# A change to a kernel

A Trainium2 kernel in raw Bass. Each change is traced through the code before it is run; then its result is given, and at the end why.

## The inputs

From the reference program:

~~~python
D_MODEL = 1024
BATCH = 1
SEQ = 512
DEPTH = 2
GRID_W = 64
CTX_LEN = 256
HEAD_DIM = 64
NA_HEADS = 4
NA_WIN_R = 8
NA_WIN_C = 16
NA_QCB = 16
NA_BAND = 32
FNET_GROUPS = 4
FNET_GROUP_DIM = 64
SWA_HEADS = 4
SWA_KV_HEADS = 2
SWA_WINDOW = 128
SWA_BLOCK = 128
HGRN_HEADS = 4
HGRN_DK = 64
HGRN_DV = 64
HGRN_CHUNK = 64
ROPE_THETA = 10000.0
EPS = 1e-6
W_A = NA_HEADS * HEAD_DIM
W_B = FNET_GROUPS * FNET_GROUP_DIM
W_C = SWA_HEADS * HEAD_DIM
W_C_KV = SWA_KV_HEADS * HEAD_DIM
W_DK = HGRN_HEADS * HGRN_DK
W_DV = HGRN_HEADS * HGRN_DV
D_MIX = W_A + W_B + W_C + W_DV
IN_SPLITS = (W_A, W_A, W_A, W_B, W_C, W_C_KV, W_C_KV, W_DK, W_DK, W_DK, W_DV, W_DV)
D_IN = sum(IN_SPLITS)
D_FF = -(-8 * D_MODEL // (3 * 256)) * 256
kernel_name = "hybrid_natten_fnet_swa_hgrn2_dit"
F32 = jnp.float32
_drawn_inputs = setup_inputs
def setup_inputs(seed: int = 0) -> dict:
    key = jax.random.key(seed)
    ks = jax.random.split(key, 20)
    nrm = lambda k, shape, s: jax.random.normal(k, shape, F32) * s
    return {
        'x': nrm(ks[0], (BATCH, SEQ, D_MODEL), 1.0),
        'c': nrm(ks[1], (BATCH, D_MODEL), 1.0),
        'ctx': nrm(ks[2], (BATCH, CTX_LEN, D_MODEL), 1.0),
        'c_ctx': nrm(ks[3], (D_MODEL,), 1.0),
        'w_ada': nrm(ks[4], (DEPTH, D_MODEL, 6 * D_MODEL), 0.5 * D_MODEL ** -0.5),
        'b_ada': nrm(ks[5], (DEPTH, 6 * D_MODEL), 0.02),
        'g_pre_mix': 1.0 + nrm(ks[6], (DEPTH, D_MODEL), 0.1),
        'g_post_mix': 1.0 + nrm(ks[7], (DEPTH, D_MODEL), 0.1),
        'g_pre_ffn': 1.0 + nrm(ks[8], (DEPTH, D_MODEL), 0.1),
        'g_post_ffn': 1.0 + nrm(ks[9], (DEPTH, D_MODEL), 0.1),
        'w_in': nrm(ks[10], (DEPTH, D_MODEL, D_IN), D_MODEL ** -0.5),
        'w_out': nrm(ks[11], (DEPTH, D_MIX, D_MODEL), D_MIX ** -0.5),
        'na_rpb': nrm(ks[12], (DEPTH, NA_HEADS, 2 * NA_WIN_R - 1, 2 * NA_WIN_C - 1), 0.2),
        'w_fnet': nrm(ks[13], (DEPTH, W_B, W_B), W_B ** -0.5),
        'swa_sink': nrm(ks[14], (DEPTH, SWA_HEADS), 1.0),
        'hgrn_lb_logits': nrm(ks[15], (2, DEPTH, W_DK), 1.0),
        'hgrn_norm_g': 1.0 + nrm(ks[16], (DEPTH, W_DV), 0.1),
        'w_ffn_in': nrm(ks[17], (DEPTH, D_MODEL, 2 * D_FF), D_MODEL ** -0.5),
        'w_ffn_out': nrm(ks[18], (DEPTH, D_FF, D_MODEL), D_FF ** -0.5),
    }
def setup_inputs(seed=0):
    import zlib
    import numpy as np
    out = dict(_drawn_inputs(seed))
    spreads = {}
    factors = {'na_rpb': 8.0, 'swa_sink': 8.0, 'hgrn_lb_logits': 3.341}
    for name, (base, spread) in spreads.items():
        noise = np.random.default_rng([zlib.crc32(name.encode()), seed]).standard_normal(out[name].shape)
        drawn = base * np.exp(spread * noise) if base else spread * noise
        out[name] = __import__('jax').numpy.asarray(drawn.astype(out[name].dtype))
    for name, factor in factors.items():
        out[name] = (out[name] * factor).astype(out[name].dtype)
    return out
~~~

## The kernel

This version passes the check below. Parts that the changes do not touch are left out, as marked.

~~~python
from contextlib import ExitStack
import numpy as np
import concourse.bass as bass
from concourse import mybir
from concourse.alu_op_type import AluOpType as ALU
ACT = mybir.ActivationFunctionType
AX_X = mybir.AxisListType.X
F32 = mybir.dt.float32
F32R = mybir.dt.float32r
U8 = mybir.dt.uint8
P = 128
D = 1024
NC = D // P
LAT, CTX = 512, 256
TOK = LAT + CTX
# ... lines 16 to 23 left out
N_PROJ, N_PROJ_CTX = 22, 12
ADA_ORDER = tuple(range(12)) + tuple(range(16, 40)) + tuple(range(12, 16))
PROJ_ORDER = (tuple(range(FF, QA)) + tuple(range(QD, N_PROJ)) + tuple(range(FF)) + tuple(range(QS, QD))
              + tuple(range(QA, QS)))
N_ALONE = 8
PAIRS_ALONE, PAIRS_BETWEEN, QUARTERS_AT = 8, 4, 12
FFN_CHUNKS = (8, 8, 6)
RING = 3
N_OUT = NC
# ... lines 33 to 38 stand in the diff
BAND = 32
BAND0 = (0, 8, 24, 32)
LEVELS = 7
ROOT_TABLES = "natural_log_exp_and_others"
KEYS = 640
STREAMS = ((0, LAT, 0), (LAT, TOK, 1))
# ... lines 45 to 48 left out
def tile_counts(layer):
    g = layer * 49
    at = {"proj": g}
# ... lines 52 to 54 left out
    for p, kc in enumerate(FFN_CHUNKS):
# ... lines 56 to 65 left out
STEP_AT = (0, 7, 10, 14, 16, 19) + tuple(19 + 3 * n for n in range(1, 13)) + \
    (57, 58, 60, 61, 63, 64, 66, 67, 70, 72, 75, 77) + (80, 84, 86, 88, 90, 93, 96)
N_STEPS = len(STEP_AT)
def steps_after(l):
    w = [block_width(l, blk) for blk in PROJ_ORDER[N_ALONE:]]
    total, past, given = NC * sum(w), 0, 0
    table = [[0] * NC for _ in PROJ_ORDER]
# ... lines 73 to 92 left out
def hybrid_kernel(nc, xT, cvec, wstream, adaT, badaT, gT, rpb, wf, sink, lbT, hgT, dftL, dftC, dftD, rotm,
                  rope, swamask, namask, lvmask, sqc, out):
    with ExitStack() as ctx:
        def sem(name):
            return ctx.enter_context(nc.semaphore(name))
# ... lines 98 to 102 left out
        def at(name, shape, dt, base, off=0):
            return nc.alloc_sbuf_tensor_at(name, shape, dt, offset=base + off)
        CH = TOK * 4
        r_x, r_h, r_big, r_f = region(NC * CH), region(2 * NC * CH), region(N_PROJ * CH), region(NC * CH)
        r_w, r_ada, r_cb = region(3 * 2 * D * 4), region(2 * D * 4), region(2 * D * 4)
# ... lines 108 to 110 left out
        h_hi = at("h_hi", [P, NC, TOK], F32R, r_h)
        h_lo = at("h_lo", [P, NC, TOK], F32R, r_h, NC * CH)
# ... lines 113 to 116 left out
        sq = at("sq", [P, 2, TOK], F32, r_big, 16 * CH)
        tmp = at("tmp", [P, 2, TOK], F32, r_big, 18 * CH)
        lnms = at("lnms", [P, TOK], F32, r_big, 20 * CH)
        rstd = at("rstd", [P, TOK], F32, r_big, 21 * CH)
        f_t = at("f_t", [P, NC, TOK], F32, r_f)
        raw = at("raw", [P, RING, D], F32, r_w)
        w_lo = at("w_lo", [P, RING, NC, P], F32R, r_w)
# ... lines 124 to 129 stand in the diff
            n = int(np.prod(shape[1:])) * (4 if dt == F32 else 1)
            small_top[0] += (n + 31) // 32 * 32
            assert small_top[0] <= 5700
            return at(name, shape, dt, r_sm, small_top[0] - (n + 31) // 32 * 32)
        consts = small("consts", [P, 3, P])
# ... lines 135 to 140 stand in the diff
        col_sc = small("col_sc", [P, NC, 2])
        col_gs = small("col_gs", [P, NC, 2])
        col_gg = small("col_gg", [P, NC, 2])
        eps_c = small("eps_c", [P, 1])
        sinks = small("sinks", [P, DEPTH, 4])
        sink8 = small("sink8", [P, DEPTH, 4])
        lbc = small("lbc", [P, 2, DEPTH, 2])
        lb = small("lb", [P, 2, 2])
        lb1 = small("lb1", [P, 2, 2])
        lbt = small("lbt", [P, 2, 2, 2])
        hgain = small("hgain", [P, DEPTH, 2])
        mx = small("mx", [P, 2, 2])
        nb = small("nb", [P, 3, 2])
        sums = small("sums", [P, 3, 2])
        rinv = small("rinv", [P, 3, 2])
        hmask = small("hmask", [P, LEVELS - 1, HD], U8)
        ident64 = small("ident64", [P, HD])
# ... lines 158 to 164 left out
        s_sb = at("s_sb", [P, 3, 2, 656], F32, r_h)
        pt_sb = at("pt_sb", [P, 2, 2 * KEYS], F32, r_h, 15744)
        na_b = at("na_b", [P, 9, 256], F32, u_at, FF * CH + 8704)
        na_v = at("na_v", [P, 2, 2, 256], F32, r_f, 2 * CH + 2048)
        na_r = at("na_r", [P, 2, 1024], F32, u_at, FF * CH)
        na_m = at("na_m", [P, 4, BAND], F32, u_at, FF * CH + 8192)
        na_q = at("na_q", [P, 2, 2, P], F32, r_f, 4 * CH)
        na_vs = at("na_vs", [P, 2, 2, 256], F32, r_f, 4 * CH + 2048)
        na_vc = at("na_vc", [P, 2, 256], F32, r_f, 2 * CH)
        sw_m = at("sw_m", [P, 3, 640], F32, r_h, 25984)
# ... lines 175 to 180 left out
        hk_l = pair("hk", lambda l: [P, 2, TOK], lambda p: (r_x, 2 * p * CH), lambda p: (r_f, 2 * p * CH))
        ha_l = pair("ha", lambda l: [P, 2, TOK], lambda p: (r_x, (4 + 2 * p) * CH), lambda p: (r_f, (4 + 2 * p) * CH))
        hq_l = pair("hq", lambda l: [P, 2, (TOK, LAT)[l]], lambda p: (r_f, 2 * p * CH), lambda p: (r_cb, 4096 * p))
        hs_l = pair("hs", lambda l: [P, (TOK, LAT)[l]], lambda p: (r_f, (6 + p) * CH), lambda p: (r_ada, 2048 * p))
        hd_l = pair("hd", lambda l: [P, 2, (TOK, LAT)[l] // 2], lambda p: (r_f, (4 + p) * CH),
                    lambda p: (r_ada, 4096 + 2048 * p))
        ho_l = pair("ho", lambda l: [P, (TOK, LAT)[l]], lambda p: (r_f, (4 + p) * CH), lambda p: (r_ada, 4096 + 2048 * p))
        hst_l = pair("hst", lambda l: [P, 2, 6, P], lambda p: ((r_f, 4 * CH), (u_at, QD * CH))[p],
                     lambda p: ((r_ada, 0), (u_at, QD * CH))[p])
        hkt_l = hk_l
        hms_l = [at(f"hms{l}", [P, TOK], F32, *((r_x, 4 * CH), (r_f, 4 * CH))[l]) for l in range(DEPTH)]
        hv = [at(f"hv{p}", [P, 6, P], F32, u_at, (IV + p) * CH) for p in range(2)]
        hatt = [at(f"hatt{p}", [P, 2, TOK], F32, u_at, (FF + 2 * p) * CH) for p in range(2)]
        ada_junk = at("ada_junk", [P, D], F32, u_at, UB * CH)
        hmask_f = at("hmask_f", [P, 2 * LEVELS, P], F32, r_f)
        psum = ctx.enter_context(nc.psum_tensor("psum", [P, 4096], F32))
        ps = [psum[:, 1024 * i:1024 * i + 1024] for i in range(4)]
# ... lines 198 to 200 left out
        raw_ld = [sem(f"raw_loaded{u}") for u in range(RING)]
        w_hi_done, w_lo_done = sem("w_hi_done"), sem("w_lo_done")
        blk_done = sem("block_product_done")
        bank_free = [sem(f"block_bank_free{u}") for u in range(2)]
        hid_hi_done, hid_lo_done = sem("hid_hi_done"), sem("hid_lo_done")
        ada_ld = [sem(f"ada_loaded{u}") for u in range(2)]
        ada_done, ada_copied = sem("ada_products_done"), sem("ada_copied")
# ... lines 208 to 213 stand in the diff
        sq_sum = sem("squares_summed")
        ada_0_ld = [sem(f"ada_first_loaded{k}") for k in range(ADA_FIRST)]
        ada_0_done = sem("ada_first_done")
        sq_ready, sq_used = sem("squares_ready"), sem("squares_used")
        rstd_ready = sem("rstd_ready")
        scaled = sem("scaled_ready")
        hhi_ready, hlo_ready = sem("h_hi_ready"), sem("h_lo_ready")
        x_upd, pn_m = sem("x_updated"), sem("post_norm_scaled")
        mix_done = sem("mixer_done")
        fn_ld, fn_a, fn_abe = sem("fnet_loaded"), sem("fnet_channels"), sem("fnet_channels_copied")
        fn_t, fn_te, fn_o = sem("fnet_tokens"), sem("fnet_tokens_folded"), sem("fnet_out")
        fn_s, fn_sc = sem("fnet_sine_sums"), sem("fnet_sine_sums_copied")
        at_ld, rope_ld = sem("swa_masks_loaded"), sem("rope_tables_loaded")
        na_ld = [sem(f"na_bias_loaded{u}") for u in range(2)]
        na_mask = sem("na_mask_loaded")
        na_bias, na_st = sem("na_bias_ready"), sem("na_block_staged")
        at_pre, at_pre_c = sem("attention_v_transposed"), sem("attention_v_copied")
        rope_p, rope_d = sem("rope_rotated"), sem("rope_done")
        at_s, at_m, at_n, at_p = sem("scores"), sem("score_max"), sem("score_max_negated"), sem("probs")
        at_r, at_k = sem("prob_sums_inverted"), sem("sink_column_restored")
        at_t, at_tc, at_pv = sem("probs_transposed"), sem("probs_t_copied"), sem("pv_done")
        at_q, at_o = sem("probs_scaled"), sem("attention_out_copied")
        nv_t, nv_c = sem("na_v_transposed"), sem("na_v_copied")
        hg_ld, hg_gate, hg_mc = sem("hgrn_masks_loaded"), sem("hgrn_gates"), sem("hgrn_masks_converted")
        hg_f = sem("hgrn_gates_bounded")
        def by_pair(name):
            return [sem(f"{name}{p}") for p in range(2)]
# ... lines 241 to 291 left out
        def tile_source(k):
            for l in range(DEPTH):
                b = k - 2 * TP[l]["proj"]
                if 0 <= b < N_PROJ:
                    return k - b + PROJ_ORDER[b]
            return k
        STEPS = [steps_after(l) for l in range(DEPTH)]
        def first_units(k):
            return ada_0[0][:, 2 * k:2 * k + 2] if k < 6 else ada_0[1][:, 2 * k - 12:2 * k - 10]
        @block.sync
        def _(sp):
# ... lines 303 to 314 stand in the diff
                    sp.dma_start(raw[:, k % RING], wstream[tile_source(k)]).then_inc(raw_ld[k % RING], 16)
            def bias_table(l, cb):
                if cb >= 2:
                    sp.wait_ge(na_bias, 4 * l + cb - 1)
                for rq in range(ROWS):
# ... lines 320 to 322 left out
                    sp.dma_start(dst, src).then_inc(na_ld[cb % 2], 16)
            def attention_tables(l):
                sp.wait_ge(mix_done, MIXERS * l + 1)
                sp.dma_start(sw_r[:], rotm).then_inc(rope_ld, 16)
                sp.dma_start(sw_cs[:], rope).then_inc(rope_ld, 16)
# ... lines 328 to 334 stand in the diff
                first_out = 2 * TP[l]["wout"]
                stream(first, first_out)
                attention_tables(l)
                stream(first_out, first_out + RING)
                sp.wait_ge(blk_done, first_out)
                sp.dma_start(sw_m[:], swamask).then_inc(at_ld, 16)
                for cb in range(2, 4):
                    bias_table(l, cb)
                first = first_out + RING
            stream(first, N_TILES)
            outT = out.rearrange("(c p) t -> p c t", p=P)
            for c in range(0, NC, 2):
                sp.wait_ge(x_upd, 2 * DEPTH * NC - NC + c + 2)
                sp.dma_start(outT[:, c:c + 2], x[:, c:c + 2, 0:LAT]).then_inc(s_out, 16)
            sp.wait_ge(s_out, 16 * NC // 2)
        @block.gpsimd
        def _(pool):
            def ada_loads(p0, n):
                for q in range(p0, p0 + n):
                    for u in range(2):
                        pool.wait_ge(ada_done, 4 * q + (2 * u - 1))
                        pool.dma_start(ada_w[:, u], adaT[2 * ADA_ORDER[q] + (2 * ADA_FIRST + u)]).then_inc(ada_ld[u], 16)
# ... lines 357 to 361 left out
            def squares(g0, b0, n, T):
                for b in range(b0, min(b0 + n, N_OUT - 1)):
                    pool.wait_ge(bank_free[b % 2], g0 + b // 2 + 2)
                    f = f_t[:, b, 0:T]
                    link(pool.tensor_tensor(sq[:, 1 if b == 0 else 0, 0:T], f, f, ALU.mult))
                    if b:
                        link(pool.tensor_tensor(sq[:, 1, 0:T], sq[:, 1, 0:T], sq[:, 0, 0:T], ALU.add))
                    if b == N_OUT - 2:
                        pool.sem_inc(sq_sum, 1)
# ... lines 371 to 386 stand in the diff
                if l == 0:
                    ada_loads(1, PAIRS_ALONE + PAIRS_BETWEEN - 1)
                def stage(cb):
                    if cb >= 2:
                        pool.wait_ge(at_s, unit0["na", l] + 2 * (cb - 1))
# ... lines 392 to 411 left out
                if l == 0:
                    pool.wait_ge(mix_done, 2)
                    for k in range(2):
                        half = xT.rearrange("(k c p) t -> k p c t", k=2, p=P)[k]
                        pool.dma_start(x[:, NC // 2 * k:NC // 2 * (k + 1)], half).then_inc(x_back, 16)
# ... lines 417 to 425 left out
        def _(act):
# ... lines 427 to 431 left out
            def split_hi(k):
                if k < N_TILES:
                    act.wait_ge(raw_ld[k % RING], 16 * (k // RING + 1))
                    act.activation(w_hi[:, k % RING].rearrange("p c n -> p (c n)"), raw[:, k % RING], ACT.Copy)\
                       .then_inc(w_hi_done, 1)
# ... lines 437 to 443 left out
            def project(l, b):
# ... lines 445 to 447 left out
                act.activation(as_product(u_t[:, blk, 0:T], T), product_of(ps[b % 2], T),
                               ACT.Silu if blk >= QD else ACT.Copy).then_inc(bank_free[b % 2], 1)
# ... lines 450 to 468 left out
            def recurrence(l):
                T = width[l]
                hk, hs, hd, hkt, hms = hk_l[l], hs_l[l], hd_l[l], hkt_l[l], hms_l[l]
                def stage_keys(i, p):
# ... lines 473 to 480 left out
                    act.activation(hs[p][:, 0:T].rearrange("p (n two m) -> p two n m", two=2, m=m),
                                   facing(hk[p][:], m, T // (2 * m)), ACT.Copy).then_inc(hg_s[p], 1)
# ... lines 483 to 510 left out
                for d in (1, 0):
                    for p in range(2):
                        act.wait_ge(hg_kt[p], 2 * l + 2 - d)
                        act.activation(hkt[p][:, d], ps[2 + p][:, 0:TOK], ACT.Copy).then_inc(hg_ktc[p], 1)
# ... lines 515 to 517 left out
                for p in range(2):
                    act.wait_ge(hg_o[p], l + 1)
                    act.activation(hatt[p][:, 1, 0:T], ps[2 + p][:, 0:T], ACT.Copy)
                    act.activation(hkt[p][:, 0, 0:T], ps[2 + p][:, 0:T], ACT.Square).then_inc(hg_sq[p], 1)
                    yield
                for p in range(2):
# ... lines 524 to 526 left out
                    act.sem_inc(hg_rs[p], 1)
                    yield
                for _ in range(7):
# ... lines 530 to 533 left out
            def ffn_in(g0, n, T):
                for i in range(n):
# ... lines 536 to 539 left out
                    act.activation(as_product(tmp[:, 0, 0:T], T), product_of(ps[0], T), ACT.Silu)\
# ... lines 541 to 543 left out
                    act.activation(hid_hi[:, i, 0:T], tmp[:, 1, 0:T], ACT.Copy).then_inc(hid_hi_done, 1)
            nsq, nn = [0], [0]
            def mean_square(src, T, ready):
                for c in range(NC):
                    ready(c)
                    if nsq[0] >= 2:
                        act.wait_ge(sq_used, nsq[0] - 1)
                    act.activation(sq[:, c % 2, 0:T], src[:, c, 0:T], ACT.Square).then_inc(sq_ready, 1)
                    nsq[0] += 1
                inverse_root(T)
            def inverse_root(T):
                act.wait_ge(sq_used, nsq[0])
                link(act.activation(lnms[:, 0:T], ps[2][:, 0:T], ACT.Ln, bias=eps_c[:, 0:1], scale=1.0 / D))
                act.activation(rstd[:, 0:T], lnms[:, 0:T], ACT.Exp, scale=-0.5).then_inc(rstd_ready, 1)
            def late_mean_square(T):
                act.activation(lnms[:, 0:T], f_t[:, NC - 1, 0:T], ACT.Square).then_inc(sq_ready, 1)
                nsq[0] += 1
# ... lines 561 to 566 stand in the diff
                        nn[0] += 1
                        act.activation(h_hi[:, c, lo:hi], tmp[:, c % 2, lo:hi], ACT.Identity,
                                       bias=col_sh[:, c, v:v + 1]).then_inc(hhi_ready, 1)
            def attention(l):
                tiles = attention_tiles(l)
                u0 = unit0["na", l]
                U, s_swa = 2 * len(tiles), 2 * len(attention_plan("na", l))
                k0 = sum(2 * len(attention_plan("swa", m)) for m in range(l))
                for s in range(U + 2):
                    if s >= 2:
# ... lines 577 to 581 left out
                        act.activation(pt_sb[:, v % 2, 0:2 * n], pt_ps[:, 0:2 * n], ACT.Copy).then_inc(at_tc, 1)
# ... lines 583 to 588 left out
                        for j in range(2):
                            p = s_sb[:, s % 3, j, KEYS - n:last]
                            act.activation(p, p, ACT.Exp, bias=nb[:, s % 3, j:j + 1], scale=SCALE,
                                           accum_out=sums[:, s % 3, j:j + 1]).then_inc(at_p, 1)
            for u in range(2):
                act.sem_inc(bank_free[u], 1)
# ... lines 595 to 610 stand in the diff
                    pre_norm(TOK, lambda c: act.wait_ge(x_upd, 2 * l * NC - NC + c + 1))
                projections(l)
                attention(l)
                def sine_sums(b):
                    act.wait_ge(fn_s, 2 * l + b + 1)
                    for lo, n, _, z in folded_streams(T):
                        act.activation(fn_z[b][:, z + 1:z + n // 2], ps[b][:, 512 + z + 1:512 + z + n // 2], ACT.Copy)\
                           .then_inc(fn_sc, 1)
                for j in range(T // P):
                    act.wait_ge(fn_a, sum(width[:l]) // P + j + 1)
                    act.activation(fn_ab[:, j], ps[j % 2][:, 0:512], ACT.Copy).then_inc(fn_abe, 1)
                for n, c in enumerate(MIX_ORDER):
# ... lines 623 to 625 left out
                    act.activation(h_hi[:, c, 0:T], f_t[:, c, 0:T], ACT.Copy).then_inc(hhi_ready, 1)
# ... lines 627 to 630 left out
                pre_norm(T, lambda c: act.wait_ge(x_upd, 2 * l * NC + c + 1))
                for p, kc in enumerate(FFN_CHUNKS):
# ... lines 633 to 643 left out
        def _(pe):
# ... lines 645 to 651 left out
            def side_by_side(g0, rhs_hi, rhs_lo, kc, T, ready, order):
                for u in range(2):
                    pe.wait_ge(w_lo_done, 2 * g0 + u + 1)
# ... lines 655 to 661 left out
            def product_phase(g0, n, rhs_hi, rhs_lo, kc, T, ready=None, order=range(NC)):
                if ready:
                    side_by_side(g0, rhs_hi, rhs_lo, kc, T, ready, order[:kc])
                for b in range(2 if ready else 0, 2 * n):
                    pe.wait_ge(w_lo_done, 2 * g0 + b + 1)
# ... lines 667 to 670 left out
            def projections(l, ready):
# ... lines 672 to 674 left out
                for b in range(2, N_PROJ):
                    pe.wait_ge(w_lo_done, 2 * g0 + b + 1)
# ... lines 677 to 683 left out
            nsq = [0]
            def mean_square(T):
                for c in range(NC):
                    pe.wait_ge(sq_ready, nsq[0] + 1)
                    for lo, hi, _ in STREAMS[:2 if T == TOK else 1]:
                        mm = pe.matmul(ps[2][:, lo:hi], ones, sq[:, c % 2, lo:hi], start=c == 0, stop=c == NC - 1)
                    mm.then_inc(sq_used, 1)
                    nsq[0] += 1
            late = [0]
            def late_mean_square(T):
# ... lines 694 to 698 left out
                mm.then_inc(sq_used, 1)
# ... lines 700 to 847 left out
            def recurrence(l):
# ... lines 849 to 876 left out
                for d in (1, 0):
# ... lines 878 to 887 left out
                    for p in range(2):
                        pe.wait_ge(hg_ktc[p], 2 * l + 2 - d)
                        for j, c in enumerate(ORDER[d][:5]):
                            mm = pe.matmul(ps[2 + p][:, P * j:P * j + P], hkt[p][:, d, P * c:P * c + P], hv[p][:, c],
# ... lines 892 to 894 left out
                for p in range(2):
# ... lines 896 to 898 left out
                    for c in range(T // P):
                        o = ps[2 + p][:, P * c:P * c + P]
# ... lines 901 to 911 left out
                for p in range(2):
                    pe.wait_ge(hg_sq[p], l + 1)
                    for lo, hi, _ in STREAMS[:2 if T == TOK else 1]:
                        mm = pe.matmul(ps[2 + p][:, lo:hi], blockones, hkt[p][:, 0, lo:hi], start=True, stop=True)
                    mm.then_inc(hg_ms[p], 1)
                    yield
                yield from attention_prepared(l)
            hh = [0]
            def chunks_split(parts):
# ... lines 921 to 931 stand in the diff
                attention(l)
                fourier(l)
                product_phase(tp["wout"], N_OUT // 2, h_hi, h_lo, NC, T, chunks_split(1), MIX_ORDER)
                late_mean_square(T)
                mean_square(T)
                ready = chunks_split(2 if full[l] else 1)
                for p, kc in enumerate(FFN_CHUNKS):
# ... lines 939 to 944 left out
        def _(dve):
# ... lines 946 to 950 left out
            def split_lo(k):
                if k < N_TILES:
                    dve.wait_ge(w_hi_done, k + 1)
                    dve.tensor_tensor(w_lo[:, k % RING].rearrange("p c n -> p (c n)"), raw[:, k % RING],
                                      w_hi[:, k % RING].rearrange("p c n -> p (c n)").bitcast(F32), ALU.subtract)\
                       .then_inc(w_lo_done, 1)
            def ada_quarters(q, junk):
                l, ql = (ADA_ORDER[q] + ADA_FIRST) // (N_ADA // 2), (ADA_ORDER[q] + ADA_FIRST) % (N_ADA // 2)
                dve.wait_ge(ada_copied, q + 1)
                for u in range(2):
                    dve.wait_ge(ada_ld[u], 16 * q + 16)
                    for v in range(2):
                        dve.wait_ge(ada_done, 4 * q + (2 * u + v + 1))
                        dve.tensor_tensor_reduce(junk, ada_w[:, u], c_b[:, v], 1.0, 0.0, ALU.mult, ALU.add,
# ... lines 965 to 968 left out
                dst = ada_c[l][:].rearrange("p n v -> p (n v)")[:, 4 * ql:4 * ql + 4]
                dve.tensor_copy(dst, ada_t[:].rearrange("p u v -> p (u v)")).then_inc(ada_copied, 1)
                yield
            def ada_pair(q):
                for _ in ada_quarters(q, ps[3][:]):
                    pass
# ... lines 975 to 977 left out
            def lo_phase(g0, n, ada=(0, 0), add=False, T=TOK):
                for i in range(n):
                    for u in range(2):
                        k = 2 * (g0 + i) + u
                        split_lo(k + 2)
                        if add:
                            dve.wait_ge(blk_done, k + 1)
                            dst = f_t[:, 2 * i + u, 0:T]
                            dve.tensor_tensor(as_product(dst, T), as_product(dst, T), product_of(ps[u], T), ALU.add)\
                               .then_inc(bank_free[u], 1)
                    if i < ada[1]:
                        ada_pair(i + ada[0])
            def ffn_in(g0, q0, n, T, ada):
# ... lines 991 to 1003 stand in the diff
                    if i < ada[1]:
                        ada_pair(i + ada[0])
            def cols(l, chunk0, dst):
                b = bada[:, l, chunk0:chunk0 + NC].unsqueeze(2).to_broadcast([P, NC, 2])
                link(dve.tensor_tensor(dst[:], ada_c[l][:, chunk0:chunk0 + NC], b, ALU.add))
# ... lines 1009 to 1011 left out
            def pre_norm(l, sh, sc, g, T):
                cols(l, sh, col_sh)
                cols(l, sc, col_sc)
                link(dve.scalar_tensor_tensor(col_gs[:], col_sc[:], 1.0, gain(l, g), ALU.add, ALU.mult))
                nrs[0] += 1
                dve.wait_ge(rstd_ready, nrs[0])
                st = STREAMS[:2 if T == TOK else 1]
                for c in range(NC + 1):
                    if c >= 2:
                        dve.wait_ge(hlo_ready, nlo[0])
                    if c < NC:
                        for lo, hi, v in st:
                            dve.scalar_tensor_tensor(tmp[:, c % 2, lo:hi], x[:, c, lo:hi], col_gs[:, c, v:v + 1],
                                                     rstd[:, lo:hi], ALU.mult, ALU.mult).then_inc(scaled, 1)
                    if c:
                        for lo, hi, v in st:
                            nhi[0] += 1
                            nlo[0] += 1
                            dve.wait_ge(hhi_ready, nhi[0])
                            dve.scalar_tensor_tensor(h_lo[:, c - 1, lo:hi], tmp[:, (c - 1) % 2, lo:hi],
                                                     col_sh[:, c - 1, v:v + 1], h_hi[:, c - 1, lo:hi].bitcast(F32),
                                                     ALU.add, ALU.subtract).then_inc(hlo_ready, 1)
                dve.wait_ge(hlo_ready, nlo[0])
            def post_norm(l, gt, g, T):
                cols(l, gt, col_gg)
                link(dve.tensor_tensor(col_gg[:], col_gg[:], gain(l, g), ALU.mult))
# ... lines 1038 to 1040 left out
                for c in range(NC + 1):
                    if c < NC:
                        for lo, hi, v in st:
                            dve.scalar_tensor_tensor(f_t[:, c, lo:hi], f_t[:, c, lo:hi], col_gg[:, c, v:v + 1],
                                                     rstd[:, lo:hi], ALU.mult, ALU.mult).then_inc(pn_m, 1)
# ... lines 1046 to 1063 left out
            def attention_prepared(l):
                sw_t, sw_v = sw_t_l[l], sw_v_l[l]
                dve.wait_ge(at_pre, l + 1)
                dve.tensor_copy(sw_v[:].rearrange("p j d -> p (j d)"), ps[3][:, 0:TOK]).then_inc(at_pre_c, 1)
                yield
                dve.wait_ge(rope_ld, 32 * (l + 1))
                for n, blk in enumerate((KS, QS, QS + 1)):
# ... lines 1071 to 1075 left out
                    dve.tensor_tensor(u_t[:, blk, 0:LAT], sw_t[:, 0], sw_t[:, 1], ALU.add).then_inc(rope_d, 1)
# ... lines 1077 to 1089 left out
            def attention(l):
# ... lines 1091 to 1093 left out
                def score_max(s):
# ... lines 1095 to 1115 left out
                    if kind == "na":
                        dve.tensor_scalar(nb[:, s % 3], mx[:, s % 2], -SCALE, None, ALU.mult).then_inc(at_n, 1)
                    else:
                        a = s % 2
                        dve.scalar_tensor_tensor(nb[:, s % 3], mx[:, s % 2], -SCALE, sinks[:, l, a:4 - a:3 - 2 * a],
                                                 ALU.mult, ALU.min).then_inc(at_n, 1)
                def normalise(v):
# ... lines 1123 to 1129 left out
                    for j in range(2):
                        p = s_sb[:, v % 3, j, KEYS - n:KEYS]
                        dve.tensor_scalar(p, p, rinv[:, v % 3, j:j + 1], None, ALU.mult).then_inc(at_q, 1)
# ... lines 1133 to 1164 left out
                dve.sem_inc(mix_done, 1)
            def level_masks():
                dve.wait_ge(hg_ld, 16)
                for g in range(2):
                    r, t = slice(64 * g, 64 * g + 64), slice(64 * g, 64 * g + 64)
                    dve.tensor_tensor(hmask[r], hmask_f[r, 0:LEVELS - 1, t], hmask_f[r, LEVELS:2 * LEVELS - 1, t], ALU.add)\
                       .then_inc(hg_mc, 1)
                link(dve.tensor_tensor(ident64[:], ident[:, 0:64], ident[:, 64:128], ALU.add))
                dve.wait_ge(hg_mc, 2)
            def projections(l):
# ... lines 1175 to 1183 stand in the diff
                    for k in range(NC):
                        if l == 0 and k % 4 == 2 and 0 <= b - QUARTERS_AT < 2 * PAIRS_BETWEEN:
                            next(quarters)
                        if k == NC // 2:
                            split_lo(2 * g0 + b + 2)
                        for _ in range(STEPS[l][b][k]):
                            next(steps)
            def recurrence(l):
# ... lines 1192 to 1200 left out
                def keys_up(i, p):
# ... lines 1202 to 1204 left out
                    dve.tensor_tensor(k, k, decay_across(l, p, i, LEVEL_AT[i], nbk, False), ALU.mult).then_inc(hg_u[p], 1)
                def queries_up(i, p):
# ... lines 1207 to 1209 left out
                    dve.tensor_tensor(q, q, decay_across(l, p, i, LEVEL_AT[i], nq, True), ALU.mult).then_inc(hg_q[p], 1)
                def mask_in(i, p):
# ... lines 1212 to 1214 left out
                    dve.copy_predicated(compact(p), mask, halves(ps[2 + p])).then_inc(hg_m[p], 1)
                for p in range(2):
                    dve.wait_ge(hg_v[p], l + 1)
                    dve.tensor_copy(hv[p][:].rearrange("p c d -> p (c d)"), ps[2 + p][:, 0:TOK]).then_inc(hg_vc[p], 1)
                    dve.wait_ge(hg_gate, 2 * l + p + 1)
                    for d in range(2 if l else 0):
# ... lines 1221 to 1223 left out
                        dve.sem_inc(hg_f, 1)
                    dve.tensor_tensor(ho[p][:, 0:T], hk[p][:, 0, 0:T], hk[p][:, 1, 0:T], ALU.add).then_inc(hg_init[p], 1)
# ... lines 1226 to 1236 left out
                    dve.sem_inc(hg_t[p], 1)
# ... lines 1238 to 1252 left out
                for d in (1, 0):
                    for p in range(2):
                        yield
                    for p in range(2):
# ... lines 1257 to 1265 left out
                        dve.sem_inc(hg_st[p], 1)
# ... lines 1267 to 1269 left out
                for p in range(2):
# ... lines 1271 to 1274 left out
                    if p:
                        dve.sem_inc(mix_done, 1)
                    yield
                yield from attention_prepared(l)
            def fourier(l):
                T = width[l]
                for b in range(2):
# ... lines 1282 to 1290 left out
                    for lo, n, _, z in st:
                        cosines = ps[b][:, z:z + n // 2 + 1]
                        dve.tensor_tensor(fn_f[:, b, lo:lo + n // 2 + 1], cosines, fn_z[b][:, z:z + n // 2 + 1], ALU.add)
                        ins = dve.tensor_tensor(backwards(fn_f[:, b, lo + n // 2 + 1:lo + n]), cosines[:, 1:n // 2],
                                                fn_z[b][:, z + 1:z + n // 2], ALU.subtract)
                    ins.then_inc(fn_te, 1)
                for n in range(2):
                    dve.wait_ge(fn_o, 2 * l + n + 1)
                    ins = dve.tensor_copy(f_t[:, 2 + n, 0:T], ps[2 + n][:, 0:T])
                ins.then_inc(mix_done, 1)
            def gate_bounds():
                link(dve.tensor_scalar(sink8[:], sinks[:], 1.0 / SCALE, None, ALU.mult))
                dve.tensor_scalar(sinks[:], sinks[:], -1.0, None, ALU.mult)
                link(dve.tensor_tensor(lb[:], lbc[:, :, 0], lbc[:, :, 1], ALU.max))
                for j in range(2):
                    ins = dve.tensor_tensor(lbt[:, j], lbc[:, :, j], lb[:], ALU.subtract)
                ins.then_inc(consts_done, 1)
                dve.wait_ge(consts_done, 3)
                link(dve.tensor_tensor(lb1[:], lbt[:, 0], lbt[:, 1], ALU.add))
# ... lines 1310 to 1344 stand in the diff
                attention(l)
                for n, c in enumerate(MIX_ORDER):
                    if n == NC - 2:
                        fourier(l)
                    nhi[0] += 1
                    nlo[0] += 1
                    dve.wait_ge(hhi_ready, nhi[0])
                    dve.tensor_tensor(h_lo[:, c, 0:T], f_t[:, c, 0:T], h_hi[:, c, 0:T].bitcast(F32),
                                      ALU.subtract).then_inc(hlo_ready, 1)
                for i in range(N_OUT // 2):
                    for u in range(2):
                        split_lo(2 * tp["wout"] + 2 * i + u + 2)
# ... lines 1357 to 1360 left out
                pre_norm(l, SH2, SC2, G_PRE_FFN, T)
                for p, kc in enumerate(FFN_CHUNKS):
# ... lines 1363 to 1365 left out
                    lo_phase(tp["out", p], N_OUT // 2, ada=a, add=p > 0, T=T)
# ... lines 1367 to 1451 left out
~~~

## The check

Each version is built for the chip and then run in the instruction-level simulator with its race detector on. The run must end, and the outputs must be finite and agree with the reference within bounds. A version can fail by a data race, a semaphore race, a deadlock, NaN or inf, wrong values, a read of memory that it has not written, or a refusal by the build. The simulator fills memory that was never written with NaN and refuses most reads of bytes that still belong to an earlier tile.

## Change 1, to the kernel above

~~~diff
--- before.py
+++ after.py
@@ -33,6 +33,9 @@
 SH1, SC1, GT1, SH2, SC2, GT2 = (NC * i for i in range(6))
 N_ADA = 6 * NC
 ADA_FIRST = (SC1 + NC) // 2
+ON_TENSOR = (3, 5, 7, 9, 11, 13)
+ON_VECTOR = tuple(k for k in range(2 * ADA_FIRST) if k not in ON_TENSOR)
+SPLITS_AFTER = 3
 G_PRE_MIX, G_POST_MIX, G_PRE_FFN, G_POST_FFN = range(4)
 RPB_W = 64
 RPB_PAD = 16
@@ -124,6 +127,8 @@
         w_hi = at("w_hi", [P, RING, NC, P], F32R, r_w, RING * D * 4)
         ada_0 = [at("ada_0a", [P, 12, D], F32, r_big), at("ada_0b", [P, 4, D], F32, r_f)]
         ada_w = at("ada_w", [P, 2, D], F32, r_ada)
+        c_row = at("c_row", [P, P], F32, r_f, 4 * D * 4)
+        ada_0t = at("ada_0t", [P, 2, D], F32, r_f, 4 * D * 4)
         c_b = at("c_b", [P, 2, D], F32, r_cb)
         small_top = [0]
         def small(name, shape, dt=F32):
@@ -135,6 +140,7 @@
         ones, ident, blockones = consts[:, 0], consts[:, 1], consts[:, 2]
         ada_c = [small(f"ada_c{l}", [P, N_ADA, 2]) for l in range(DEPTH)]
         ada_t = small("ada_t", [P, 2, 2])
+        c_col = small("c_col", [P, 2, NC])
         bada = small("bada", [P, DEPTH, N_ADA])
         gcol = small("gcol", [P, DEPTH, 4, NC])
         col_sh = small("col_sh", [P, NC, 2])
@@ -208,6 +214,10 @@
         x_back = sem("x_loaded_again")
         x_ld = [sem(f"x_loaded{k}") for k in range(2)]
         s_in, s_cin, s_cb = sem("inputs_loaded"), sem("c_loaded"), sem("c_activated")
+        s_sqc, s_colb = sem("squares_loaded"), sem("c_columns_activated")
+        s_row0, s_col, s_colt = sem("c_rows_cleared"), sem("c_rows_loaded"), sem("c_rows_turned")
+        x_sq, x_sum, x_sums = sem("x_squares_ready"), sem("x_square_added"), sem("x_squares_summed")
+        ada_0_t, ada_0_tc, ada_0_m = sem("ada_first_turned"), sem("ada_first_turned_copied"), sem("ada_first_products")
         s_out = sem("output_stored")
         consts_done = sem("small_consts_done")
         dve_chain, act_chain, pool_chain = sem("dve_chain"), sem("act_chain"), sem("pool_chain")
@@ -303,12 +313,14 @@
             for v in range(2):
                 sp.dma_start(c_b[:, v], bass.AP(cvec.tensor, v * D, [[0, P], [1, D]])).then_inc(s_cin, 16)
             for k in range(ADA_FIRST):
-                if k == ADA_FIRST // 2 + 1:
-                    sp.wait_ge(x_ld[0], 16)
                 sp.dma_start(first_units(k), adaT[2 * k:2 * k + 2].rearrange("u p d -> p u d")).then_inc(ada_0_ld[k], 16)
-                if k == ADA_FIRST // 2:
-                    for u in range(RING):
+                if k < 2:
+                    half = xT.rearrange("(k c p) t -> k p c t", k=2, p=P)[k]
+                    sp.dma_start(x[:, NC // 2 * k:NC // 2 * (k + 1)], half).then_inc(x_ld[k], 16)
+                if k == 1:
+                    for u in range(2):
                         sp.dma_start(raw[:, u], wstream[tile_source(u)]).then_inc(raw_ld[u], 16)
+            sp.dma_start(raw[:, 2], wstream[tile_source(2)]).then_inc(raw_ld[2], 16)
             def stream(k0, k1):
                 for k in range(k0, k1):
                     sp.wait_ge(blk_done, k - RING + 1)
@@ -328,7 +340,7 @@
                 sp.dma_start(na_m[:], namask).then_inc(na_mask, 16)
                 for cb in range(2):
                     bias_table(l, cb)
-            sp.wait_ge(ada_0_done, 4 * ADA_FIRST)
+            sp.wait_ge(ada_0_done, 2 * len(ON_VECTOR) + 1)
             sp.dma_start(hmask_f[:], lvmask).then_inc(hg_ld, 16)
             first = RING
             for l in range(DEPTH):
@@ -371,16 +383,21 @@
             def folded_tables(dst, table, n):
                 pool.dma_start(dst[:, :, 0:n // 2 + 1], table[:, :, 0, 0:n // 2 + 1]).then_inc(fn_ld, 16)
                 pool.dma_start(dst[:, :, n // 2 + 1:n], table[:, :, 1, 1:n // 2]).then_inc(fn_ld, 16)
-            pool.dma_start(consts[:], sqc.rearrange("k p n -> p k n")).then_inc(s_in, 16)
-            pool.wait_ge(ada_0_ld[0], 16)
-            for k in range(2):
-                half = xT.rearrange("(k c p) t -> k p c t", k=2, p=P)[k]
-                pool.dma_start(x[:, NC // 2 * k:NC // 2 * (k + 1)], half).then_inc(x_ld[k], 16)
+            pool.wait_ge(s_row0, 1)
+            pool.dma_start(c_row[0:2 * NC], cvec.rearrange("v (k p) -> (v k) p", p=P)).then_inc(s_col, 16)
+            pool.dma_start(consts[:], sqc.rearrange("k p n -> p k n")).then_inc(s_sqc, 16)
             pool.dma_start(bada[:], badaT).then_inc(s_in, 16)
             pool.dma_start(gcol[:], gT).then_inc(s_in, 16)
             pool.dma_start(sinks[:], bass.AP(sink.tensor, 0, [[0, P], [4, DEPTH], [1, 4]])).then_inc(s_in, 16)
             pool.dma_start(lbc[:], lbT).then_inc(s_in, 16)
             pool.dma_start(hgain[:], hgT).then_inc(s_in, 16)
+            for c in range(1, NC):
+                pool.wait_ge(x_sq, c + 1)
+                left = sq[:, 0] if c == 1 else tmp[:, 0]
+                pool.tensor_tensor(tmp[:, 0], left, sq[:, c % 2], ALU.add).then_inc(x_sum, 1)
+                pool.wait_ge(x_sum, c)
+            pool.sem_inc(x_sums, 1)
+            pool.wait_ge(ada_0_ld[ADA_FIRST - 1], 16)
             for u in range(2):
                 pool.dma_start(ada_w[:, u], adaT[2 * ADA_FIRST + u]).then_inc(ada_ld[u], 16)
             for l in range(DEPTH):
@@ -561,6 +578,8 @@
                 inverse_root(T)
             def pre_norm(T, ready):
                 mean_square(x, T, ready)
+                modulate(T)
+            def modulate(T):
                 for c in range(NC):
                     for lo, hi, v in STREAMS[:2 if T == TOK else 1]:
                         act.wait_ge(scaled, nn[0] + 1)
@@ -595,16 +614,37 @@
             act.wait_ge(s_cin, 32)
             act.activation(c_b[:].rearrange("p v d -> p (v d)"), c_b[:].rearrange("p v d -> p (v d)"),
                            ACT.Silu).then_inc(s_cb, 1)
+            act.wait_ge(s_colt, 1)
+            act.activation(c_col[:].rearrange("p v k -> p (v k)"), ps[3][:, 0:2 * NC], ACT.Silu).then_inc(s_colb, 1)
             act.preload_act_table_set(ROOT_TABLES)
+            def x_squares(half):
+                act.wait_ge(x_ld[half], 16)
+                for c in range(NC // 2 * half, NC // 2 * (half + 1)):
+                    if c >= 2:
+                        act.wait_ge(x_sum, c - 1)
+                    act.activation(sq[:, c % 2], x[:, c], ACT.Square).then_inc(x_sq, 1)
+            def turned_copy(n):
+                act.wait_ge(ada_0_t, n + 1)
+                if n >= 2:
+                    act.wait_ge(ada_0_m, n - 1)
+                act.activation(ada_0t[:, n % 2], ps[n % 2][:], ACT.Copy).then_inc(ada_0_tc, 1)
+            x_squares(0)
+            turned_copy(0)
+            x_squares(1)
             for u in range(2):
                 act.wait_ge(raw_ld[u], 16)
                 act.activation(w_hi[:, u].rearrange("p c n -> p (c n)"), raw[:, u], ACT.Copy).then_inc(w_hi_done, 1)
+            for n in range(1, len(ON_TENSOR) - 1):
+                turned_copy(n)
             for l in range(DEPTH):
                 tp, T = TP[l], width[l]
                 if l == 0:
-                    act.wait_ge(s_in, 16 * 6)
                     act.wait_ge(consts_done, 1)
-                    pre_norm(TOK, lambda c: act.wait_ge(x_ld[2 * c // NC], 16))
+                    nsq[0] += 1
+                    inverse_root(TOK)
+                    turned_copy(len(ON_TENSOR) - 1)
+                    act.wait_ge(s_in, 16 * 5)
+                    modulate(TOK)
                     act.wait_ge(consts_done, 2)
                     act.activation(lbt[:], lbt[:], ACT.Exp).then_inc(consts_done, 1)
                 else:
@@ -921,11 +961,42 @@
                 base = hh[0]
                 hh[0] += NC * parts
                 return lambda k: pe.wait_ge(hlo_ready, base + (k + 1) * parts)
+            def first_modulation():
+                def turn(n):
+                    k = ON_TENSOR[n]
+                    pe.wait_ge(ada_0_ld[k // 2], 16)
+                    if n >= 2:
+                        pe.wait_ge(ada_0_tc, n - 1)
+                    for j in range(NC):
+                        mm = pe.transpose(ps[n % 2][:, P * j:P * j + P], first_units(k // 2)[:, k % 2, P * j:P * j + P], ident)
+                    mm.then_inc(ada_0_t, 1)
+                def products(n):
+                    pe.wait_ge(ada_0_tc, n + 1)
+                    for j in range(NC):
+                        mm = pe.matmul(ps[2][:, TOK + 2 * n:TOK + 2 * n + 2], ada_0t[:, n % 2, P * j:P * j + P], c_col[:, :, j],
+                                       start=j == 0, stop=j == NC - 1)
+                    mm.then_inc(ada_0_m, 1)
+                pe.wait_ge(s_sqc, 16)
+                pe.wait_ge(s_col, 16)
+                pe.transpose(ps[3][:, 0:P], c_row[:], ident).then_inc(s_colt, 1)
+                turn(0)
+                pe.wait_ge(s_colb, 1)
+                for n in range(1, len(ON_TENSOR)):
+                    if n == len(ON_TENSOR) - 1:
+                        pe.wait_ge(x_sums, 1)
+                        for lo, hi, _ in STREAMS:
+                            mm = pe.matmul(ps[2][:, lo:hi], ones, tmp[:, 0, lo:hi], start=True, stop=True)
+                        mm.then_inc(sq_used, 1)
+                        nsq[0] += 1
+                    turn(n)
+                    products(n - 1)
+                products(len(ON_TENSOR) - 1)
             for l in range(DEPTH):
                 tp, T = TP[l], width[l]
                 if l == 0:
-                    pe.wait_ge(s_in, 16 * 6)
-                mean_square(TOK)
+                    first_modulation()
+                else:
+                    mean_square(TOK)
                 projections(l, chunks_split(2))
                 for u in range(2):
                     pe.wait_ge(bank_free[u], tp["wout"] + 1)
@@ -991,13 +1062,13 @@
                 for i in range(n):
                     k = 2 * (g0 + i)
                     split_lo(k + 2)
-                    split_lo(k + 3)
                     dve.wait_ge(blk_done, k + 2)
                     dve.wait_ge(bank_free[0], i + (g0 + 2))
                     dve.wait_ge(hid_lo_done, i + (q0 + 1))
                     dve.wait_ge(hid_hi_done, i + (q0 + 1))
                     dve.tensor_tensor(as_product(tmp[:, 1, 0:T], T), as_product(tmp[:, 0, 0:T], T), product_of(ps[1], T),
                                       ALU.mult).then_inc(bank_free[1], 1)
+                    split_lo(k + 3)
                     dve.wait_ge(hid_hi_done, i + (q0 + 2))
                     dve.tensor_tensor(hid_lo[:, i, 0:T], tmp[:, 1, 0:T], hid_hi[:, i, 0:T].bitcast(F32),
                                       ALU.subtract).then_inc(hid_lo_done, 1)
@@ -1175,9 +1246,10 @@
                 g0 = TP[l]["proj"]
                 for b in range(N_ALONE):
                     split_lo(2 * g0 + b + 2)
-                    if l == 0 and b < N_ALONE - 1:
-                        ada_pair(b + 1)
+                    if l == 0:
+                        ada_pair(b)
                 if l == 0:
+                    gate_bounds()
                     level_masks()
                 steps, quarters = recurrence(l), pairs_between()
                 for b in range(N_ALONE, N_PROJ):
@@ -1310,35 +1382,35 @@
                 link(dve.reciprocal(lb1[:], lb1[:]))
                 link(dve.tensor_tensor(lb[:], lbt[:, 1], lb1[:], ALU.mult))
                 link(dve.tensor_tensor(lb1[:], lbt[:, 0], lb1[:], ALU.mult))
+            dve.memset(c_row[:], 0.0).then_inc(s_row0, 1)
             dve.memset(eps_c[:], EPS).then_inc(consts_done, 1)
             for count in (hid_hi_done, hid_lo_done, ada_done, ada_copied):
                 dve.sem_inc(count, 1)
             dve.wait_ge(s_cb, 1)
-            for k in range(2 * ADA_FIRST):
-                if k % 2 == 0:
-                    dve.wait_ge(ada_0_ld[k // 2], 16)
+            dve.wait_ge(s_colb, 1)
+            for n, k in enumerate(ON_VECTOR):
+                dve.wait_ge(ada_0_ld[k // 2], 16)
                 for v in range(2):
-                    if 2 * k + v:
-                        dve.wait_ge(ada_0_done, 2 * k + v)
+                    if 2 * n + v:
+                        dve.wait_ge(ada_0_done, 2 * n + v)
                     dve.tensor_tensor_reduce(ps[3][:], first_units(k // 2)[:, k % 2], c_b[:, v], 1.0, 0.0, ALU.mult,
                                              ALU.add, ada_c[0][:, k, v:v + 1]).then_inc(ada_0_done, 1)
-            for u in range(2):
-                dve.wait_ge(w_hi_done, u + 1)
-                dve.tensor_tensor(w_lo[:, u].rearrange("p c n -> p (c n)"), raw[:, u],
-                                  w_hi[:, u].rearrange("p c n -> p (c n)").bitcast(F32), ALU.subtract)\
-                   .then_inc(w_lo_done, 1)
-            dve.wait_ge(s_in, 16 * 6)
+                if n == SPLITS_AFTER - 1:
+                    for u in range(2):
+                        split_lo(u)
+            dve.wait_ge(ada_0_m, len(ON_TENSOR))
+            dve.tensor_copy(ada_c[0][:, ON_TENSOR[0]:ON_TENSOR[-1] + 1:2],
+                            ps[2][:, TOK:TOK + 2 * len(ON_TENSOR)].rearrange("p (n v) -> p n v", v=2)).then_inc(ada_0_done, 1)
+            dve.wait_ge(s_in, 16 * 5)
+            dve.wait_ge(s_sqc, 16)
             for k in range(2):
                 dve.wait_ge(x_ld[k], 16)
-            dve.wait_ge(ada_0_done, 4 * ADA_FIRST)
+            dve.wait_ge(ada_0_done, 2 * len(ON_VECTOR) + 1)
             for l in range(DEPTH):
                 tp, T = TP[l], width[l]
                 if l:
                     dve.wait_ge(ada_copied, 41)
                 pre_norm(l, SH1, SC1, G_PRE_MIX, TOK)
-                if l == 0:
-                    ada_pair(0)
-                    gate_bounds()
                 projections(l)
                 for u in range(2):
                     dve.wait_ge(bank_free[u], tp["wout"] + 1)
~~~

### Trace

Step 1. Hunks in order.
- Constants: `ON_TENSOR` (six units), `ON_VECTOR` (the other ten), `SPLITS_AFTER = 3`.
- `c_row` and `ada_0t` at `r_f` + 16384.
- Small tile `c_col`.
- Ten new semaphores.
- SP: x halves now load on SP after `ada_0_ld` 0 and 1, raw 0 and 1 after k == 1, raw 2 last. The `hmask_f` load waits `2 * len(ON_VECTOR) + 1`.
- Pool: loads `c_row` and consts, sums x squares into `tmp[:, 0]`, signals `x_sums`.
- ACT: `modulate` split out of `pre_norm`; new `c_col`, `x_squares`, `turned_copy`; layer 0 uses `inverse_root` then `modulate`.
- PE: `first_modulation` writes `ps[0..3]` and replaces layer 0's `mean_square`.
- DVE `ffn_in`: `split_lo(k + 3)` moves later.
- DVE `projections`: `ada_pair(0)` to `ada_pair(7)` inside the loop, and `gate_bounds()` after it.
- DVE prologue: reduced loop, `split_lo(0)` and `split_lo(1)`, copy out of `ps[2]`; `ada_pair(0)` and `gate_bounds()` leave the spot before `projections(l)`.

Step 2. Do the new buffers overlap live bytes? CH = 3072, so `r_f` is 24576 bytes. `ada_0b` takes 16384; `ada_0t` is 2 x 4096 and ends at 24576. `c_row` shares the first 512 bytes of `ada_0t[:, 0]`. ACT overwrites it in `turned_copy(0)` after `ada_0_t` >= 1, and the PE issues `turn(0)` after the transpose of `c_row`; ACT has also already waited `s_colt` >= 1. `ada_0a` is 12 x 4096 = 49152 = 16 CH, exactly up to `sq`. No collision here. The listed small tiles come to about 4.3 KB with `c_col`'s 64 bytes, against the 5700 assert; a few small declarations may be among lines left out.

Step 3. Is `c_col` right and written before its read? DVE clears `c_row` (`s_row0`), Pool waits and loads rows 0 to 15, PE waits `s_sqc` and `s_col`, ACT applies Silu to `ps[3][:, 0:16]`. Row v*8+k becomes column v*8+k, which matches `[P, 2, NC]`. DVE writes `ps[3][:]` only after `dve.wait_ge(s_colb, 1)`. The chain is complete.

Step 4. Do the tensor products equal the vector ones? `ada_0t[k, 128j+m]` is unit[m, 128j+k], and the moving operand `c_col[:, :, j]` is [128, 2]. The result is the sum over d of unit[m, d] c[v, d], at columns 768+2n. Units 3, 5, ..., 13 match the slice `3:14:2`, shape [P, 6, 2]. The values agree.

Step 5. Do the x squares survive slot reuse? For c = 2, ACT waits `x_sum` >= 1, and Pool's c = 1 add has then read `sq[:, 0]` and `sq[:, 1]`. For c = 7 it waits 6, and slot 1's reader was c = 5. Pool waits `x_sum` >= c between its own dependent adds. `x_sums` comes after `x_sum` = 7, and DVE rewrites `tmp` only after `rstd_ready`. That path is ordered.

Step 6. Counts. `ada_0_done`: twenty reduces plus one copy gives 21, which SP and DVE both await. `s_in` drops from six to five loads, matching `16 * 5`, with `s_sqc` separate. In `turned_copy`, n = 2 waits `ada_0_m` >= 1, freeing slot 0; `turn(2)` waits `ada_0_tc` >= 1. Counts agree with the waits.

Step 7. Do groups and readers in `ps[2]` stay apart? Columns 512 to 1023 are one bank, holding both the second stream's sums (512 to 767) and the products (768 to 779). At n = 5 the order is sums, `turn(5)`, `products(4)`, so no group is open when `start=True` clears the bits. But ACT's Ln reads `ps[2][:, 0:768]` after `sq_used` >= 1, while `products(4)` needs only `ada_0_tc` >= 5, incremented before that Ln. Nothing orders that write against that read. The Trainium skill's PSUM page says a TensorE write and a ScalarE read of one bank and quadrant at the same time collide even in disjoint columns. The overlap depends on time: eight transposes of `turn(5)` lie between. `products(5)` needs `ada_0_tc` = 6, which follows the Ln, so it is safe. This stays a possible fault, on bytes that do not overlap.

Step 8. The moved `gate_bounds()`: does anyone wait on it earlier than its new place? It increments `consts_done` in `ins.then_inc(consts_done, 1)`. The printed increments are the eps memset (to 1), this one (to 2) and ACT's `lbt` Exp (to 3), and `dve.wait_ge(consts_done, 3)` inside `gate_bounds` fits that total. ACT in layer 0 runs `modulate(TOK)`, then `act.wait_ge(consts_done, 2)`, the Exp, and only then `projections(l)`. So ACT enters layer 0's projections only after DVE is inside `gate_bounds`.

Step 9. Can DVE reach `gate_bounds`? After `pre_norm`, DVE enters `projections(0)`. TP[0]["proj"] is 0, so at b = 0 it runs `split_lo(2)`, which does `dve.wait_ge(w_hi_done, 3)`. ACT's increments before its `consts_done` wait are the two of `for u in range(2)`: `w_hi_done` = 2. Is there another earlier source of the third? `split_hi` is not called in the printed `x_squares`, `turned_copy`, `inverse_root` or `modulate`, and the hunk shows the whole layer-0 branch. Any later `split_hi(2)` is behind ACT's wait.

Step 10. Follow the cycle. DVE waits for `w_hi_done` = 3, which only ACT raises after `consts_done` = 2. ACT waits for `consts_done` = 2, which only DVE raises after the eight trips of the `N_ALONE` loop, the first of which is blocked. Each engine executes its own stream in order, so neither can pass. Before the change `gate_bounds()` stood ahead of `projections(l)`, so the max step raised the count before the first `split_lo(2)`. PE may finish its first pair of blocks from tiles 0 and 1, but it cannot raise either count. The cycle holds on every schedule.

Step 11. The `ffn_in` move: DVE splits k + 3 after its product instead of before. `blk_done` >= k + 2 was already awaited there, and PE's tile k + 3 belongs to the next pair. ACT's order in those lines is left out; the run does not get that far.

Step 12. Weighing. The values and buffers of the new modulation path hold. The Ln against `products(4)` in one bank is a possible conflict that depends on timing and would come earlier in the run. The wait cycle between ACT's `consts_done` 2 and DVE's `w_hi_done` 3 is certain, at the start of layer 0's projections. The forecast is a deadlock.

Verdict before the run: it deadlocks (chance of passing: 3 in 100).

### Result

The version failed with a data race.

~~~text
PsumBankConflict: PSUM bank conflict (core 0): Activation READ(psum) and the earlier PE WRITE(psum) both use PSUM bank 5, partitions 0-31, and nothing orders them: the earlier instruction is PE instruction #89 and engine Activation is only synchronized with PE instructions through #75.
Prior Instruction I-2692 :  PE Matmult out=[dt.float32@psum_set+2824:[[4096, 128], [1, 2]]] in=[dt.float32@c_col_73_set+5:[[16, 128], [8, 2]], dt.float32@ada_0t_67_set+640:[[2048, 128], [1, 128]]] start_tensor_calc=False stop_tensor_calc=False tile_size=(128, 128) tile_position=(0, 0) 
Current Instruction I-1089 : ACT Activation wait:S[squares_used]>=1 out=[dt.float32@lnms_57_set:[[768, 128], [1, 768]]] in=[dt.float32@psum_set+2048:[[4096, 128], [1, 768]], dt.float32@eps_c_80_set:[[1, 128], [1, 1]], 0.0009765625, 0] func=ActivationFunctionType.Ln  update:S[act_chain]++1
~~~

## Trying a fix

Step 7: 2824 is 2048 + 768 + 8, `products(4)`; I-1089 is the Ln, bank 5. An ACT wait on `ada_0_m` closes it. Steps 8 to 10's cycle needs `gate_bounds()` earlier; PE's new `nsq[0] += 1` counts a `sq_ready` nobody raises.

~~~diff
--- before.py
+++ after.py
@@ -642,4 +642,5 @@
                     act.wait_ge(consts_done, 1)
                     nsq[0] += 1
+                    act.wait_ge(ada_0_m, len(ON_TENSOR) - 1)
                     inverse_root(TOK)
                     turned_copy(len(ON_TENSOR) - 1)
@@ -988,5 +989,4 @@
                             mm = pe.matmul(ps[2][:, lo:hi], ones, tmp[:, 0, lo:hi], start=True, stop=True)
                         mm.then_inc(sq_used, 1)
-                        nsq[0] += 1
                     turn(n)
                     products(n - 1)
@@ -1250,5 +1250,4 @@
                         ada_pair(b)
                 if l == 0:
-                    gate_bounds()
                     level_masks()
                 steps, quarters = recurrence(l), pairs_between()
@@ -1412,4 +1411,6 @@
                     dve.wait_ge(ada_copied, 41)
                 pre_norm(l, SH1, SC1, G_PRE_MIX, TOK)
+                if l == 0:
+                    gate_bounds()
                 projections(l)
                 for u in range(2):
~~~

`products(4)` needs `ada_0_tc` 5, which ACT raises before its new wait, so no cycle arises; `products(5)` already follows the Ln. `gate_bounds()` meets ACT's wait before `split_lo(2)`. PE's `sq_ready` count starts at 0 again, matching ACT's increments. The main remaining risk is `ada_pair(7)`, now after `split_lo(9)`: the recurrence's first writes to `ps[3]` may rely on the old order in left-out lines. A pass is likelier than not. Chance of passing: 70 in 100.

The patched version passed the check.

The run confirms that `act.wait_ge(ada_0_m, len(ON_TENSOR) - 1)` removes the conflict and that the three edits together pass; the patched version was not run on a chip. That wait cures the fault and gives up the Ln's overlap with `turn(5)`. Moving `gate_bounds()` gives up its later place. Neither that move nor the `nsq` deletion was tested alone: the failing run ended before the waits they mend, and the patched run passed those waits with both edits in place.

## Why change 1 failed

The deciding rule, from the Trainium skill's PSUM page and the message, goes by bank and quadrant: disjoint bytes still need an order between two engines. Before the change, layer 0's `mean_square` gave the PE only square sums to write into `ps[2]`, and `sq_used` covered them all before the Ln.

On a chip the page gives error 1004 and mostly wrong read data if the two overlap in time; the transposes between make that a matter of timing (not run).

The trace in hindsight. Step 7 found the exact pair and showed that nothing orders it. Step 12 then ranked it below the deadlock as "a possible conflict that depends on timing", as if the race detector needed the two to meet in time. Step 7's pair lies at a place that the run reaches before layer 0's projections.

Step 7's "This stays a possible fault" was already too weak, since a pair that nothing orders in one bank and quadrant fails this check whatever the timing.

The failing run did not reach the cycle of steps 8 to 10. The printed lines support it, but no run shows it; the patched version has `gate_bounds()` ahead of `projections(l)` again.

Step 6's "Counts agree with the waits" is false for one count that it left out. The PE's `nsq[0] += 1` in `first_modulation` moves its next `sq_ready` wait on by one, while `x_squares` raises `x_sq` instead. ACT's own `nsq[0] += 1` is right, since `sq_used` does rise by one.

Two small slips do not bear on the forecast. Step 1 counts "Ten new semaphores", but the hunk declares eleven. Step 10 says that the max step raised the count, but `ins.then_inc(consts_done, 1)` sits on the last `ALU.subtract` after it.

To carry over. When small products are put in the spare columns of a PSUM bank, list every other engine's access to that bank in the same 32-partition quadrants and find a semaphore path for each pair. A pair with no such path is a failure for this race detector, however far apart the two seem in time.
